# A change to a kernel

A Trainium2 kernel in Tile for eight cores. Each change is traced through the code before it is run; then its result is given, and at the end why.

## The inputs

From the reference program:

~~~python
D_MODEL = 1024
BATCH = 1
SEQ = 256
DEPTH = 2
CHUNK = 64
D_FF = 2816
MIX_W = 256
N_BRANCH = 4
S5_GROUPS = 16
S5_GROUP_CH = MIX_W // S5_GROUPS
S5_STATE = 64
POOL_WINDOWS = (2, 4, 8, 16)
POOL_GROUP_CH = MIX_W // len(POOL_WINDOWS)
RW_HEAD = 64
RW_HEADS = MIX_W // RW_HEAD
RW_W_RANK = 64
RW_A_RANK = 64
RW_G_RANK = 128
RW_GN_EPS = 64e-5
CONV_W = 3
NORM_EPS = 1e-6
SPLIT_POINTS = tuple(MIX_W * i for i in range(1, 9))
IN_WIDTH = 8 * MIX_W + N_BRANCH * D_MODEL
kernel_name = 'hybrid_gated_s5_pool_rwkv7_shortconv_macaron'
~~~

The reference program's inputs, by name, type and shape, before any split over the cores:

~~~text
x: bfloat16 [1, 256, 1024]
ffn1_norm: bfloat16 [2, 1024]
ffn1_w_gate: bfloat16 [2, 1024, 2816]
ffn1_w_up: bfloat16 [2, 1024, 2816]
ffn1_w_down: bfloat16 [2, 2816, 1024]
mix_norm: bfloat16 [2, 1024]
w_in: bfloat16 [2, 1024, 6144]
s5_lambda_re: bfloat16 [2, 16, 64]
s5_lambda_im: bfloat16 [2, 16, 64]
s5_log_dt: bfloat16 [2, 16]
s5_b_re: bfloat16 [2, 16, 64, 16]
s5_b_im: bfloat16 [2, 16, 64, 16]
s5_c_re: bfloat16 [2, 16, 16, 64]
s5_c_im: bfloat16 [2, 16, 16, 64]
s5_d: bfloat16 [2, 256]
s5_w_glu: bfloat16 [2, 256, 256]
pool_w: bfloat16 [2, 4, 64, 64]
pool_scale: bfloat16 [2, 256]
rwkv_mu_rkv: bfloat16 [2, 3, 256]
rwkv_mu_wag: bfloat16 [2, 3, 1024]
rwkv_w0: bfloat16 [2, 256]
rwkv_w1: bfloat16 [2, 1024, 64]
rwkv_w2: bfloat16 [2, 64, 256]
rwkv_a0: bfloat16 [2, 256]
rwkv_a1: bfloat16 [2, 1024, 64]
rwkv_a2: bfloat16 [2, 64, 256]
rwkv_g1: bfloat16 [2, 1024, 128]
rwkv_g2: bfloat16 [2, 128, 256]
rwkv_k_k: bfloat16 [2, 256]
rwkv_k_a: bfloat16 [2, 256]
rwkv_r_k: bfloat16 [2, 4, 64]
rwkv_ln_w: bfloat16 [2, 256]
rwkv_ln_b: bfloat16 [2, 256]
conv_w: bfloat16 [2, 3, 256]
w_branch: bfloat16 [2, 4, 256, 1024]
w_out: bfloat16 [2, 1024, 1024]
ffn2_norm: bfloat16 [2, 1024]
ffn2_w_gate: bfloat16 [2, 1024, 2816]
ffn2_w_up: bfloat16 [2, 1024, 2816]
ffn2_w_down: bfloat16 [2, 2816, 1024]
final_norm: bfloat16 [1024]
~~~

## The kernel

This version passes the check below. Parts that the changes do not touch are left out, as marked.

~~~python
import math
import numpy as np
import ml_dtypes
import concourse.bass as bass
from concourse import mybir
BF = mybir.dt.bfloat16
F32 = mybir.dt.float32
ACT = mybir.ActivationFunctionType
ALU = mybir.AluOpType
MULT, ADD, SUB, MAX = ALU.mult, ALU.add, ALU.subtract, ALU.max
D, S, F, L = 1024, 256, 2816, 2
FC = F // 8
KAPPA = 0.5 * math.exp(-0.5)
BIG = 2.0 ** 40
LNBIG = 40.0 * math.log(2.0)
MAGIC = 1.5 * 2.0 ** 23
def input_shard_spec():
    c8 = ("core_a", "core_b", "hbm")
    return {
        "ffn1_w_gate": (None, None, c8), "ffn1_w_up": (None, None, c8), "ffn1_w_down": (None, c8, None),
        "ffn2_w_gate": (None, None, c8), "ffn2_w_up": (None, None, c8), "ffn2_w_down": (None, c8, None),
        "x": (None, c8, None),
# ... lines 23 to 29 left out
def _const_tables():
# ... lines 31 to 46 left out
    MA = [strict, incl, incl]
    cols = [ident, iota, strict, m8t, m8n, l128n] + lv + MA
    ct = np.concatenate(cols, 1).astype(ml_dtypes.bfloat16)
    pw = np.zeros((4, 256, 256), np.float32)
    ss = np.arange(256)[:, None]
    tt = np.arange(256)[None, :]
    for g, w in enumerate((2, 4, 8, 16)):
        pw[g] = ((ss <= tt) & (ss > tt - w)) / np.minimum(tt + 1, w) - (ss == tt)
    return ct, pw.astype(ml_dtypes.bfloat16)
def kernel(tc, ins, outs):
    nc = tc.nc
    out = outs[0]
    G = [list(range(8))]
    pin = [False]
    class Ordered:
        def __init__(self, eng):
            self.eng = eng
        def __getattr__(self, name):
            f = getattr(self.eng, name)
            if not callable(f):
                return f
            def call(*a, **k):
                r = f(*a, **k)
                if pin[0] and hasattr(r, "ins"):
                    tc.keep_in_program_order(r)
                return r
            return call
    V, A, P = Ordered(nc.vector), Ordered(nc.scalar), Ordered(nc.gpsimd)
    class T:
        @staticmethod
        def matmul(*a, **k):
            return tc.keep_in_program_order(nc.tensor.matmul(*a, **k))
        @staticmethod
        def transpose(*a, **k):
            return tc.keep_in_program_order(nc.tensor.transpose(*a, **k))
# ... lines 82 to 88 left out
    oth0 = head * 64 + (1 - half) * 32
    from contextlib import ExitStack
    with ExitStack() as es:
        cp = es.enter_context(tc.sbuf_pool(name="consts", bufs=1))
        wp = es.enter_context(tc.sbuf_pool(name="wts", bufs=2))
        mp = es.enter_context(tc.sbuf_pool(name="mixw", bufs=1))
        xp = es.enter_context(tc.sbuf_pool(name="xch", bufs=1))
        kp = es.enter_context(tc.sbuf_pool(name="work", bufs=1))
        pp = es.enter_context(tc.psum_pool(name="pp", bufs=4))
        pq_ = es.enter_context(tc.psum_pool(name="pq", bufs=3))
        pw_ = es.enter_context(tc.psum_pool(name="pw", bufs=1))
        def ps(shape=(128, 512), dt=F32, name="ps"):
            return pp.tile(list(shape), dt, tag="ps", name=name)
        def psb(shape=(128, 512), dt=F32, name="psb"):
            return pq_.tile(list(shape), dt, tag="psb", name=name)
        wps = pw_.tile([128, 512], F32, tag="psw", name="wps")
        def wt(shape, dt, name):
            return kp.tile(list(shape), dt, tag=ALIAS.get(name, name), name=name)
        ALIAS = {f"sn{j}": f"sm{j}" for j in range(4)}
        ALIAS.update(ph="sm0", rd="sm1", mt0="lp", th="th", zz="zz")
        rbuf = [xp.tile([128, 2, 8, 128], BF, name=f"rbuf{i}") for i in range(2)]
        hbuf = [xp.tile([128, 8, 256], BF, name=f"hbuf{i}") for i in range(2)]
        ybuf = [[xp.tile([128, 2, 256], BF, name=f"yb{l}_{g}") for g in range(4)] for l in range(L)]
        xr = cp.tile([32, 1024], BF, name="xr")
        nc.sync.dma_start(out=xr[:], in_=ins["x"][0])
        ct = cp.tile([128, ct_np.shape[1] - 384], BF, name="ct")
        idt = cp.tile([128, 384], BF, name="idt")
        nc.scalar.dma_start(out=idt[:], in_=ct_d[:, 0:384])
        o = [0]
        def col(n):
            o[0] += n
            return ct[:, o[0] - n:o[0]]
# ... lines 121 to 126 left out
        MA = col(384).rearrange("p (a t) -> p a t", a=3)
        gr_ = cp.tile([56, 128], BF, name="gr_")
# ... lines 129 to 131 left out
        mur = cp.tile([48, 128], BF, name="mur")
        SHARED = ("gw", "la", "lb", "stk", "rkv", "glu", "s5z", "s5b")
        def src8(src, n=8):
            return src.to_broadcast([1, n])
        def hold(dst, src):
            P.tensor_copy(dst, src)
        def load_mix_a(l, src):
            w = s5w[l]
            def mt(shape, dt, name):
                tag = name if name in SHARED else f"{name}{l}"
                return mp.tile(list(shape), dt, tag=tag, name=f"{name}{l}")
            win = ins["w_in"][l].rearrange("(k p) c -> p k c", p=128)
            rkv = mt([128, 8, 256], BF, "rkv")
            raw = mp.tile([128, 8, 256], BF, tag="lraw", name="lraw")
# ... lines 146 to 162 left out
            def prep_lora():
                for j, (a, b) in enumerate(((0, 64), (64, 128), (128, 256))):
                    P.tensor_tensor(lb[:, :, a:b], raw[:, :, a:b], muf[:, l, j, :].unsqueeze(2).to_broadcast([128, 8, b - a]), MULT)
                V.tensor_tensor(la[:], raw[:], lb[:], SUB)
# ... lines 167 to 176 left out
            def prep_pv():
                V.tensor_copy(pv[0:64, 0:8], pvb[:, :, l])
                V.tensor_scalar(pv[0:64, 8:10], pv[0:64, 0:2], 0.5, None, MULT)
                V.tensor_scalar(pv[0:64, 10:11], pv[0:64, 3:4], -0.5, 1.0, MULT, ADD)
                V.tensor_scalar(pv[0:64, 11:12], pv[0:64, 3:4], 0.5, None, MULT)
                V.tensor_scalar(pv[0:64, 12:15], pv[0:64, 5:8], -1.0, 1.0, MULT, ADD)
                V.tensor_copy(pv[64:128, 0:15], pv[0:64, 0:15])
                V.tensor_scalar(brk[:], blk2[:], pv[:, 4:5], None, MULT)
# ... lines 185 to 191 left out
        def load_mix_b(l, src):
            w = s5w[l]
            def mt(shape, dt, name):
                tag = name if name in SHARED else f"{name}{l}"
                return mp.tile(list(shape), dt, tag=tag, name=f"{name}{l}")
# ... lines 197 to 202 left out
            def prep_sv():
                V.tensor_copy(svf[:], svb[:, :, l])
                for j in range(3):
                    V.tensor_scalar(cd[:, j, :], ident[0:32, 0:32], svf[:, 2 + j:3 + j], None, MULT)
# ... lines 207 to 223 left out
            def prep_glu():
                for q in range(2):
                    for j in range(2):
                        P.tensor_copy(glp[:, q, j, :].rearrange("p (r i) -> p r i", r=8),
                                      glu[:, q, :].rearrange("p (r j i) -> p j r i", r=8, j=2)[:, j])
# ... lines 229 to 234 left out
        def load_s5(l, w):
            def mt(shape, dt, name):
                return mp.tile(list(shape), dt, tag=f"{name}{l}", name=f"{name}{l}")
            f = mt([128, 24], F32, "s5f")
            def c(k):
                return f[:, k:k + 1]
            def prep_a():
                V.tensor_copy(f[:, 0:3], s5p[:, :, l])
                A.activation(c(3), c(2), ACT.Exp)
                V.tensor_tensor(c(4), c(0), c(3), MULT)
                A.activation(c(5), c(4), ACT.Exp)
# ... lines 246 to 302 left out
        def load_ffn(nm, l, src=None):
            g = wp.tile([128, 8, FC], BF, tag="wg", name="wg")
            u = wp.tile([128, 8, FC], BF, tag="wu", name="wu")
            d = wp.tile([128, 3, 1024], BF, tag="wd", name="wd")
# ... lines 307 to 319 left out
        ones = cp.tile([128, 128], BF, name="ones")
        V.memset(ones[:], 1.0)
        mhalf = cp.tile([128, 2], F32, name="mhalf")
        V.memset(mhalf[:], -0.5)
        cst = cp.tile([128, 4], F32, name="cst")
# ... lines 325 to 327 left out
        dum = cp.tile([1, 2], F32, name="dum")
        o1f = cp.tile([128, 128], F32, name="o1f")
        V.memset(o1f[:], 1.0)
        shp = [cp.tile([128, 129], F32, name=f"shp{j}") for j in range(2)]
        shp2 = cp.tile([64, 257], F32, name="shp2")
# ... lines 333 to 335 left out
        cz = cp.tile([32, 258], BF, name="cz")
        V.memset(cz[:, 0:2], 0.0)
        cp2 = cp.tile([128, 129], F32, name="cp2")
        V.memset(cp2[:, 0:1], 0.0)
        blk2 = cp.tile([128, 2], BF, name="blk2")
# ... lines 341 to 343 left out
        fil = cp.tile([128, 512], BF, name="fil")
        V.memset(fil[:], 0.0)
        identf = cp.tile([128, 128], F32, name="identf")
# ... lines 347 to 349 left out
        s5p = cp.tile([128, 3, 2], BF, name="s5p")
# ... lines 351 to 354 left out
        s5b = cp.tile([128, 2, 2, 16], BF, name="s5b")
        s5c = cp.tile([32, 2, 2, 128], BF, name="s5c")
# ... lines 357 to 362 left out
        svb = cp.tile([32, 5, 2], BF, name="svb")
# ... lines 364 to 367 left out
        gnf = cp.tile([128, 56], F32, name="gnf")
        muf = cp.tile([128, 2, 3, 8], BF, name="muf")
        pvb = cp.tile([64, 8, 2], BF, name="pvb")
# ... lines 371 to 376 left out
        lnb = cp.tile([128, 2, 2, 64], BF, name="lnb")
# ... lines 378 to 381 left out
        pwt = cp.tile([128, 2, 256], BF, name="pwt")
        nc.sync.dma_start(out=pwt[:], in_=pw_d[bass.ds(head, 1), :, :].rearrange("a (b p) t -> p (a b) t", p=128))
        xt = cp.tile([128, 8, 32], F32, name="xt")
        NSEM = 1 + 6 * 3 + L * 4
        all_out = [t[:] for t in rbuf + hbuf] + [t[:] for l in range(L) for t in ybuf[l]]
        with tc.collective(replica_groups=G, shared_outs=all_out, sems=NSEM) as cc:
            si = [0]
            hi = [0]
            def nsem():
                si[0] += 1
                return cc.sems[si[0] - 1]
            def gather(dst, src):
                s = nsem()
                inc = cc.remote_dma_broadcast_einops(dst[:], src[:], remote_sem=s, repeat="R p f -> S p R f")
                cc.wait_inc(s, inc, acquire=[dst[:]])
            def warm(lhsT, n):
                for _ in range(n):
                    T.matmul(wps[:], lhsT=lhsT, rhs=fil[:], start=True, stop=True)
            def preload(func, src):
                A.activation(dum[0:1, 0:1], src, func, scale=0.0, bias=cst[0:1, 2:3])
            def norm(gi, nxt):
                sq = wt([128, 8, 32], BF, "sq")
                xg = wt([128, 8, 32], F32, "xg")
                pst = ps([128, 32], F32, "pst")
                for hh in range(2):
                    ks = slice(4 * hh, 4 * hh + 4)
                    A.activation(sq[:, ks], xt[:, ks], ACT.Square)
                    P.tensor_tensor(xg[:, ks], xt[:, ks], gnf[:, gi + 4 * hh:gi + 4 * hh + 4].unsqueeze(2).to_broadcast([128, 4, 32]), MULT)
                    for k in range(4 * hh, 4 * hh + 4):
                        T.matmul(pst[:], lhsT=ones[:], rhs=sq[:, k, :], start=(k == 0), stop=(k == 7))
                warm(sq[:, 4:8, :].rearrange("p k s -> p (k s)"), 3)
                ms = wt([128, 32], F32, "ms")
                A.activation(ms[:], pst[:], ACT.Sqrt, scale=1.0 / D, bias=cst[:, 0:1])
                rs = wt([128, 32], F32, "rs")
                V.reciprocal(rs[:], ms[:])
                if nxt is not None:
                    preload(nxt, ms[0:1, 0:1])
                hn = kp.tile([128, 8, 32], BF, tag="hn", name="hn")
                V.tensor_tensor(hn[:], xg[:], rs[:].unsqueeze(1).to_broadcast([128, 8, 32]), MULT)
                return hn
            def norm_gather(gi, nxt):
                hn = norm(gi, nxt)
                warm(hn[:, 0:4, :].rearrange("p k s -> p (k s)"), 5)
                hb = hbuf[hi[0] % 2]
                hi[0] += 1
                s = nsem()
                inc = cc.remote_dma_broadcast_einops(hb[:], hn[:].rearrange("p k s -> p (k s)"), remote_sem=s, repeat="R p f -> S p R f")
                cc.wait_inc(s, inc, acquire=[hb[:]])
                return hb
            ri = [0]
            def push_reduce(mm, scale):
# ... lines 433 to 435 left out
                for hh in range(2):
                    pt = kp.tile([128, 8, 4, 32], BF, tag=f"part{hh}", name=f"part{hh}")
# ... lines 438 to 457 left out
            def ffn(hb, wts, mid=()):
# ... lines 459 to 461 left out
                for c in range(3):
# ... lines 463 to 472 left out
                    sg = kp.tile([128, 256], F32, tag="sg", name="sg")
# ... lines 474 to 480 left out
                def mm(b):
                    if b >= 6:
                        pd = ps([128, 256], F32, f"pd{b}")
                        for c in range(2):
                            T.matmul(pd[:], lhsT=d[:, c, 128 * b:128 * b + 128], rhs=act[:, c, :], start=(c == 0), stop=False)
                    else:
                        pd = pds[b]
                    T.matmul(pd[:], lhsT=d[0:96, 2, 128 * b:128 * b + 128], rhs=act[0:96, 2, :], start=False, stop=True)
                    return pd[:]
                push_reduce(mm, 0.5)
            def proj(dst, wt_, c0, m, hb, last=True):
                for k in range(8):
                    T.matmul(dst, lhsT=wt_[:, k, c0:c0 + m], rhs=hb[:, :, 32 * k:32 * k + 32], start=(k == 0), stop=(last and k == 7))
            def proj_shift(dst, wt_, c0, m, hb):
                d3 = dst.rearrange("p (r s) -> p r s", r=8)
                for k in range(8):
                    T.matmul(d3[:, :, 1:32], lhsT=wt_[:, k, c0:c0 + m], rhs=hb[:, :, 32 * k:32 * k + 31], start=False, stop=False)
                    T.matmul(d3[:, 1:8, 0:1], lhsT=wt_[:, k, c0:c0 + m], rhs=hb[:, 0:7, 32 * k + 31:32 * k + 32], start=False, stop=(k == 7))
            def bcast_y(l, g, src):
                s = nsem()
                dst = ybuf[l][g]
                inc = cc.remote_dma_broadcast_einops(dst[:], src[:], remote_sem=s, repeat="R (j i) f -> S (R i) j f", sizes={"j": 2})
                cc.wait_inc(s, inc, acquire=[dst[:]])
            def mixer(l, hb, w):
                pv = w["pv"]
                def pc(j, p=slice(0, 128)):
                    return pv[p, j:j + 1]
                H = (slice(0, 64), slice(64, 128))
                TQ = (slice(0, 128), slice(128, 256))
                sv = {}
                pin[0] = True
                late = []
                def defer(n, fn):
                    late.append([n, fn])
                def background():
                    svf = w["svf"]
                    pst = psb([128, 256], F32, "pstk")
                    sv["pst"] = pst
                    for k in range(8):
                        T.matmul(pst[:], lhsT=w["stk"][:, k, :], rhs=hb[:, :, 32 * k:32 * k + 32], start=(k == 0), stop=(k == 7))
                        yield
                    ua = wt([32, 256], BF, "ua")
                    stks = wt([128, 256], F32, "stks")
                    sv["stks"] = stks
                    sv["e_ua"] = lambda: A.copy(ua[:], pst[0:32, :])
                    sv["e_stk"] = lambda: A.copy(stks[:], pst[:])
                    pvu = psb([128, 256], F32, "pvu")
                    for k in range(8):
                        T.matmul(pvu[:], lhsT=w["rkv"][:, k, 128:256], rhs=hb[:, :, 32 * k:32 * k + 32], start=(k == 0), stop=(k == 7))
                        yield
                    vv = wt([64, 256], BF, "vv")
                    ubs = wt([64, 256], BF, "ubs")
                    def e_pvu():
                        A.activation(shp2[:, 1:257], pvu[0:64, :], ACT.Copy, scale=pc(7, H[0]))
                        A.copy(ubs[:], pvu[64:128, :])
                        V.scalar_tensor_tensor(vv[:], pvu[0:64, :], pc(14, H[0]), shp2[:, 0:256], MULT, ADD)
                    sv["e_pvu"] = e_pvu
                    pbu = psb([128, 2, 256], F32, "pbu")
                    cs = w["cs"]
                    cos, sin = cs[:, 0, :], cs[:, 1, :]
                    m = [wt([128, 256], F32, f"sm{j}") for j in range(4)]
                    bus = wt([128, 2, 256], F32, "bus")
                    def e_bus():
                        A.copy(bus[:], pbu[:])
                        P.tensor_tensor(m[0][:], bus[:, 0, :], cos, MULT)
                        P.tensor_tensor(m[1][:], bus[:, 1, :], sin, MULT)
                        P.tensor_tensor(m[0][:], m[0][:], m[1][:], ADD)
                        P.tensor_tensor(m[2][:], bus[:, 1, :], cos, MULT)
                        P.tensor_tensor(m[3][:], bus[:, 0, :], sin, MULT)
                        P.tensor_tensor(m[2][:], m[2][:], m[3][:], SUB)
                    sv["e_bus"] = e_bus
                    gr = wt([128, 256], F32, "gr")
                    gi = wt([128, 256], F32, "gi")
                    mg = w["mag"].to_broadcast([128, 256])
                    n = [wt([128, 256], F32, f"sn{j}") for j in range(4)]
                    hr = wt([128, 256], BF, "hr")
                    him = wt([128, 256], BF, "him")
                    def s5_scan():
                        V.tensor_tensor_scan(gr[:], mg, m[0][:], 0.0, MULT, ADD)
                        V.tensor_tensor_scan(gi[:], mg, m[2][:], 0.0, MULT, ADD)
                        P.tensor_tensor(n[0][:], gr[:], cos, MULT)
                        P.tensor_tensor(n[1][:], gi[:], sin, MULT)
                        P.tensor_tensor(hr[:], n[0][:], n[1][:], SUB)
                        P.tensor_tensor(n[2][:], gi[:], cos, MULT)
                        P.tensor_tensor(n[3][:], gr[:], sin, MULT)
                        P.tensor_tensor(him[:], n[2][:], n[3][:], ADD)
                    sv["s5"] = s5_scan
                    for j in range(2):
                        T.matmul(pbu[:, j, :], lhsT=w["bt"][:, j, :], rhs=ua[:], start=True, stop=True)
                        yield
                    plg = psb([128, 256], F32, "plg")
                    d3 = plg[:].rearrange("p (r s) -> p r s", r=8)
# ... lines 573 to 580 left out
                    defer(3, lambda: A.activation(lgs[:], plg[:], ACT.Tanh, scale=0.5))
                    pvt = psb([128, 2, 64], BF, "pvt")
                    for q in range(2):
                        T.transpose(pvt[:, q, :], vv[:, TQ[q]], ident[0:64, 0:64])
                    vt = wt([128, 2, 64], BF, "vt")
                    defer(3, lambda: A.copy(vt[:], pvt[:]))
                    sv["vt"] = vt
                    yield
                    pub = psb([128, 2, 64], BF, "pub")
                    for q in range(2):
                        T.transpose(pub[:, q, :], ubs[:, TQ[q]], ident[0:64, 0:64])
                    ubt = wt([128, 2, 64], BF, "ubt")
                    defer(3, lambda: A.copy(ubt[:], pub[:]))
                    yield
                    gth = wt([128, 4, 256], F32, "gth")
                    sv["gth"] = gth
                    def gate(g):
                        pgt = psb([128, 256], F32, "pgt")
                        for k in range(8):
                            T.matmul(pgt[:], lhsT=w["gw"][:, k, 128 * g:128 * g + 128], rhs=hb[:, :, 32 * k:32 * k + 32], start=(k == 0), stop=(k == 7))
                            yield
                        defer(3, lambda: A.activation(gth[:, g, :], pgt[:], ACT.Tanh, scale=0.5))
                    yield from gate(3)
                    pg = psb([128, 2, 64], F32, "pgg")
                    for q in range(2):
                        T.matmul(pg[:, q, :], lhsT=lgs[:, TQ[q]], rhs=w["lg2"][:], start=True, stop=False)
                        T.matmul(pg[:, q, :], lhsT=ones[:], rhs=w["lg2"][:], start=False, stop=True)
                    gsb = wt([128, 2, 64], F32, "gsb")
                    defer(3, lambda: A.copy(gsb[:], pg[:]))
                    sv["gsb"] = gsb
                    yield
                    ppl = psb([64, 256], F32, "ppl")
                    for q in range(2):
                        T.matmul(ppl[:], lhsT=ubt[:, q, :], rhs=pwt[:, q, :], start=(q == 0), stop=(q == 1))
                        yield
                    pl = wt([64, 256], BF, "pl")
                    defer(3, lambda: A.copy(pl[:], ppl[:]))
                    pcv = psb([32, 256], F32, "pcv")
                    for j in range(3):
                        T.matmul(pcv[:], lhsT=w["cd"][:, j, :], rhs=cz[:, j:j + 256], start=(j == 0), stop=(j == 2))
                        yield
                    yd = wt([32, 256], BF, "yd")
                    def e_yd():
                        V.tensor_tensor(yd[:], pcv[:], stks[64:96, :], MULT)
                        bcast_y(l, 3, yd[:])
                    defer(2, e_yd)
                    pyb = psb([32, 256], F32, "pyb")
                    T.matmul(pyb[:], lhsT=w["pw"][:], rhs=pl[:], start=True, stop=True)
                    yb = wt([32, 256], BF, "ybv")
                    def e_yb():
                        A.activation(yb[:], pyb[:], ACT.Copy, scale=svf[:, 1:2])
                        bcast_y(l, 1, yb[:])
                    defer(2, e_yb)
                    yield
                    pys = psb([32, 256], F32, "pys")
                    T.matmul(pys[:], lhsT=w["ctt"][:, 0, :], rhs=hr[:], start=True, stop=False)
                    T.matmul(pys[:], lhsT=w["ctt"][:, 1, :], rhs=him[:], start=False, stop=True)
                    uf = wt([32, 256], F32, "uf")
                    A.activation(uf[:], stks[0:32, :], ACT.Copy, scale=svf[:, 0:1])
                    ys = wt([32, 256], F32, "ys")
                    yq = wt([32, 256], F32, "yq")
                    ga = wt([32, 256], BF, "ga")
                    def g1():
                        V.tensor_tensor(ys[:], pys[:], uf[:], ADD)
                        V.scalar_tensor_tensor(yq[:], ys[:], 0.044715, ys[:], MULT, MULT)
                        V.scalar_tensor_tensor(yq[:], yq[:], 1.0, ys[:], ADD, MULT)
                        A.activation(yq[:], yq[:], ACT.Tanh, scale=0.7978845608028654)
                    def g3():
                        V.scalar_tensor_tensor(ga[:], yq[:], 1.0, ys[:], ADD, MULT)
                        bcast_y(l, 0, ga[:])
                    yield
                    defer(2, g1)
                    defer(5, g3)
                    yield from gate(1)
                    yield from gate(0)
                    yield from gate(2)
                def conv_in():
                    V.tensor_tensor(cz[:, 2:258], sv["pst"][96:128, :], sv["stks"][32:64, :], MULT)
                bg = background()
                def fill(n):
                    for _ in range(n):
                        end = next(bg, "end") == "end"
                        for e in list(late):
                            e[0] -= 1
                            if e[0] <= 0:
                                late.remove(e)
                                e[1]()
                        if end and not late:
                            break
                prk = ps([128, 256], F32, "prk")
                proj(prk[:], w["rkv"], 0, 128, hb)
                plw = ps([128, 256], F32, "plw")
                proj(plw[:], w["la"], 0, 128, hb, last=False)
                proj_shift(plw[:], w["lb"], 0, 128, hb)
                def lerp(j, src, dt):
                    s_ = shp[j]
                    z = wt([128, 128], dt, f"rkvs{j}")
                    A.activation(s_[H[0], 1:129], src[:, 0:128], ACT.Copy, scale=pc(5 + j, H[0]))
                    A.activation(s_[H[1], 0:129], src[:, 127:256], ACT.Copy, scale=pc(5 + j, H[0]))
                    for q in range(2):
                        V.scalar_tensor_tensor(z[H[q], :], src[:, TQ[q]], pc(12 + j, H[0]), s_[H[q], 0:128], MULT, ADD)
                    return z
                kk_ = lerp(1, prk[64:128, :], F32)
                k2 = wt([128, 128], BF, "k2")
                A.activation(k2[:], kk_[:], ACT.Square, scale=pc(2))
                psn = ps([128, 2], F32, "psn")
                T.matmul(psn[:], lhsT=k2[:], rhs=blk2[:], start=True, stop=True)
# ... lines 688 to 692 left out
                V.tensor_copy(rb2[:], r2[:].unsqueeze(2).to_broadcast([128, 2, 64]))
                fill(8)
                lw = wt([128, 256], BF, "lw")
                A.activation(lw[0:64], plw[0:64], ACT.Tanh)
                V.tensor_copy(lw[64:128], plw[64:128])
                fill(1)
                sv["e_ua"]()
                pz = [ps([128, 128], F32, f"pz{j}") for j in range(2)]
                for j in range(2):
                    for q in range(2):
                        T.matmul(pz[j][H[q], :], lhsT=w["l2"][H[j], :], rhs=lw[H[j], TQ[q]], start=True, stop=True)
                thw = wt([128, 128], F32, "thw")
                A.activation(thw[:], pz[0][:], ACT.Tanh, scale=0.5, bias=pc(8))
                V.tensor_tensor_scan(cp2[:, 1:129], thw[:], o1f[:], 0.0, ADD, ADD)
                tha = wt([128, 128], F32, "tha")
                A.activation(tha[:], pz[1][:], ACT.Tanh, scale=0.5, bias=pc(9))
                b1 = wt([128, 128], F32, "b1")
                V.scalar_tensor_tensor(b1[:], tha[:], 1.0, kk_[:], ADD, MULT)
                pr2 = ps([128, 128], F32, "pr2b")
                T.matmul(pr2[:], lhsT=rb2[:].rearrange("p q c -> p (q c)"), rhs=identf[:], start=True, stop=True)
                bb = wt([128, 128], F32, "bbv")
                V.scalar_tensor_tensor(bb[:], b1[:], pc(2), pr2[:], MULT, MULT)
                ep = wt([128, 129], F32, "ep")
                en = wt([128, 128], F32, "en")
                A.activation(ep[:], cp2[:], ACT.Exp, scale=-KAPPA)
                A.activation(en[:], cp2[:, 1:129], ACT.Exp, scale=KAPPA, bias=cst[:, 1:2])
                AR = wt([128, 2, 128], BF, "AR")
                Bt = wt([128, 128], BF, "Bt")
                Kt = wt([128, 128], BF, "Kt")
                Bt2 = wt([128, 128], BF, "Bt2")
                Kt2 = wt([128, 128], BF, "Kt2")
                V.scalar_tensor_tensor(AR[:, 0, :], kk_[:], pc(2), ep[:, 0:128], MULT, MULT)
                V.tensor_tensor(Bt[:], bb[:], en[:], MULT)
                fill(9)
                sv["e_bus"]()
                kf = wt([128, 128], F32, "kf")
                A.activation(kf[:], tha[:], ACT.Identity, scale=pc(11), bias=pc(10))
                sv["e_stk"]()
                pN = []
                for q in range(2):
                    p_ = ps([128, 2, 128], F32, f"pN{q}")
                    T.matmul(p_[:, 0, :], lhsT=Bt[H[q]], rhs=AR[H[q], 0, :], start=True, stop=True)
                    T.matmul(p_[:, 1, :], lhsT=AR[H[q], 0, :], rhs=Bt[H[q]], start=True, stop=True)
                    pN.append(p_)
                QQ = []
                for q in range(2):
# ... lines 739 to 744 left out
                NL = []
                def lvl(i):
                    t_ = wt([128, 2, 128], BF, f"NL{i}")
                    V.tensor_tensor(t_[:], NTd[:], lvm[i].unsqueeze(1).to_broadcast([128, 2, 128]), MULT)
                    NL.append(t_)
                lvl(0)
                k32 = wt([128, 128], F32, "k32")
                P.tensor_tensor(k32[:], kk_[:], kf[:], MULT)
                P.tensor_tensor(Kt[:], k32[:], en[:], MULT)
                def ar(q):
                    return AR[H[q]].rearrange("p a t -> p (a t)")
                def ev(q, dst, src):
                    if q == 0:
                        V.tensor_copy(dst, src)
                    else:
                        A.copy(dst, src)
                N2, Yq, N4, XX = [None] * 2, [None] * 2, [None] * 2, [None] * 2
                fill(4)
                for q in range(2):
                    n, nt = QQ[q]
                    pq = ps([128, 2, 128], F32, f"pq{q}")
                    T.matmul(pq[:, 0, :], lhsT=nt, rhs=n, start=True, stop=True)
                    T.matmul(pq[:, 1, :], lhsT=n, rhs=nt, start=True, stop=True)
                    N2[q] = wt([128, 2, 128], BF, f"N2{q}")
                    ev(q, N2[q][:], pq[:])
                for i in range(1, 4):
                    lvl(i)
                A128 = wt([128, 128], BF, "A128")
                V.tensor_tensor(A128[:], pN[1][:, 1, :], l128n, MULT)
                dcy = ep[0:64, 128:129]
                A.activation(Bt2[H[1]], Bt[H[0]], ACT.Copy, scale=dcy)
                sv["e_pvu"]()
                fill(3)
                for q in range(2):
                    n, nt = QQ[q]
# ... lines 780 to 785 left out
                    T.matmul(py[:, 1, :], lhsT=n, rhs=ident, start=False, stop=False)
                    T.matmul(py[:, 1, :], lhsT=ident, rhs=N2[q][:, 1, :], start=False, stop=False)
                    T.matmul(py[:, 1, :], lhsT=N2[q][:, 0, :], rhs=nt, start=False, stop=True)
                    p4 = ps([128, 128], F32, f"p4{q}")
                    T.matmul(p4[:], lhsT=N2[q][:, 0, :], rhs=N2[q][:, 1, :], start=True, stop=True)
                    Yq[q] = wt([128, 2, 128], BF, f"Y{q}")
                    ev(q, Yq[q][:], py[:])
                    N4[q] = wt([128, 128], BF, f"N4{q}")
                    ev(q, N4[q][:], p4[:])
                rr = lerp(0, prk[0:64, :], F32)
                V.tensor_tensor(AR[:, 1, :], rr[:], ep[:, 1:129], MULT)
                rk = wt([128, 128], BF, "rk")
                P.tensor_tensor(rk[:], rr[:], k32[:], MULT)
                A.activation(Kt2[H[1]], Kt[H[0]], ACT.Copy, scale=dcy)
                fill(2)
                def merge(q, X, Pm, nm, need_x=True):
                    first = Pm is None
                    px = ps([128, 2, 128], F32, f"px{q}")
                    Xn = wt([128, 2, 128], BF, nm)
                    if need_x:
                        T.matmul(px[:, 0, :], lhsT=ident, rhs=X[:, 0, :], start=True, stop=False)
                        T.matmul(px[:, 0, :], lhsT=N4[q][:] if first else X[:, 1, :], rhs=X[:, 0, :] if first else Pm, start=False, stop=True)
                    T.matmul(px[:, 1, :], lhsT=ident, rhs=X[:, 1, :], start=True, stop=False)
                    T.matmul(px[:, 1, :], lhsT=X[:, 0, :] if first else Pm, rhs=N4[q][:] if first else X[:, 1, :], start=False, stop=True)
                    if need_x:
                        ev(q, Xn[:], px[:])
                    else:
                        ev(q, Xn[:, 1, :], px[:, 1, :])
                    return Xn
                for q in range(2):
                    XX[q] = merge(q, Yq[q], None, f"Xa{q}")
                    fill(2)
                conv_in()
                sv["s5"]()
                def pairs_a():
                    p_ = psb([128, 3, 128], F32, "pka")
                    T.matmul(p_[:, 0:2, :], lhsT=Kt[H[0]], rhs=ar(0), start=True, stop=True)
                    T.matmul(p_[:, 2, :], lhsT=Bt[H[0]], rhs=AR[H[0], 1, :], start=True, stop=True)
                    t_ = wt([128, 3, 128], BF, "SA")
                    V.tensor_tensor(t_[:], p_[:], MA, MULT)
                    sv["SA"] = t_
                def pairs_b():
                    p_ = psb([128, 3, 128], F32, "pkb")
                    T.matmul(p_[:, 0:2, :], lhsT=Kt[H[1]], rhs=ar(1), start=True, stop=True)
                    T.matmul(p_[:, 2, :], lhsT=Bt[H[1]], rhs=AR[H[1], 1, :], start=True, stop=True)
                    t_ = wt([128, 3, 128], BF, "SB")
                    V.tensor_tensor(t_[:], p_[:], MA, MULT)
                    sv["SB"] = t_
                def pairs_c():
                    p_ = psb([128, 4, 128], F32, "pkc")
                    T.matmul(p_[:, 0:2, :], lhsT=Kt2[H[1]], rhs=ar(1), start=True, stop=True)
                    T.matmul(p_[:, 2, :], lhsT=Bt2[H[1]], rhs=AR[H[1], 1, :], start=True, stop=True)
                    T.matmul(p_[:, 3, :], lhsT=AR[H[1], 0, :], rhs=Bt2[H[1]], start=True, stop=True)
                    t_ = wt([128, 4, 128], BF, "SC")
                    A.activation(t_[:], p_[:], ACT.Copy, scale=BIG)
                    sv["SC"] = t_
                def rhs():
                    vt, SA, SB, SC = sv["vt"], sv["SA"], sv["SB"], sv["SC"]
                    p_ = psb([128, 2, 64], F32, "prhs")
                    T.matmul(p_[:, 0, :], lhsT=SA[:, 0, :], rhs=vt[:, 0, :], start=True, stop=True)
                    T.matmul(p_[:, 1, :], lhsT=SC[:, 0, :], rhs=vt[:, 0, :], start=True, stop=False)
                    T.matmul(p_[:, 1, :], lhsT=SB[:, 0, :], rhs=vt[:, 1, :], start=False, stop=True)
                    R = wt([128, 2, 64], BF, "RR")
                    A.copy(R[:], p_[:])
                    sv["R"] = R
                def bonus():
                    pbo = psb([128, 2], F32, "pbo")
                    T.matmul(pbo[:], lhsT=rk[:], rhs=w["brk"][:], start=True, stop=True)
                    bon = wt([128, 2], F32, "bon")
                    A.copy(bon[:], pbo[:])
                    bv = wt([128, 2, 64], F32, "bv")
                    vt, gsb = sv["vt"], sv["gsb"]
                    for q in range(2):
                        V.scalar_tensor_tensor(bv[:, q, :], vt[:, q, :], bon[:, q:q + 1], lnb[:, 1, l, :], MULT, ADD)
                    pgb = wt([128, 2, 64], F32, "pgb")
                    P.tensor_tensor(pgb[:], gsb[:], bv[:], MULT)
                    lgw = wt([128, 2, 64], F32, "lgw")
                    P.tensor_tensor(lgw[:], gsb[:], lnb[:, 0, l, :].unsqueeze(1).to_broadcast([128, 2, 64]), MULT)
                    sv["pgb"], sv["lgw"] = pgb, lgw
                extra = [pairs_a, pairs_c, pairs_b, rhs]
                for i in range(3):
                    Pms = []
                    for q in range(2):
                        pm = ps([128, 128], F32, f"pm{q}")
                        T.matmul(pm[:], lhsT=NL[i][:, q, :], rhs=XX[q][:, 0, :], start=True, stop=True)
                        Pm = wt([128, 128], BF, f"Pm{q}{i % 2}")
                        A.copy(Pm[:], pm[:])
                        Pms.append(Pm)
                        fill(1)
                    if extra:
                        extra.pop(0)()
                    for q in range(2):
                        XX[q] = merge(q, XX[q], Pms[q][:], f"X{'ba'[i % 2]}{q}", need_x=(i < 2))
                        fill(2)
                for e in extra:
                    e()
                SA, SB, SC, R, vt = sv["SA"], sv["SB"], sv["SC"], sv["R"], sv["vt"]
                XT = [XX[q][:, 1, :] for q in range(2)]
                Ys, Us = [], []
# ... lines 885 to 888 left out
                T.matmul(pys1[:, 64:192], lhsT=XT[1], rhs=SC[:, 3, :], start=True, stop=True)
                for q, p_ in ((0, pys0), (1, pys1)):
                    y_ = wt([128, 64 + 128 * q], BF, f"Ys{q}")
                    ev(q, y_[:], p_[:])
                    Ys.append(y_)
                ph_ = ps([128, 128], F32, "phh")
                T.matmul(ph_[:], lhsT=ident, rhs=ident, start=True, stop=False)
                T.matmul(ph_[:], lhsT=A128[:], rhs=XT[1], start=False, stop=True)
                IH = wt([128, 128], BF, "IH")
                V.tensor_copy(IH[:], ph_[:])
                fill(2)
                Pm_ = []
                for q in range(2):
                    pm = ps([128, 64], F32, f"pms{q}")
                    T.matmul(pm[:], lhsT=NL[3][:, q, :], rhs=Ys[q][:, 0:64], start=True, stop=True)
                    Pm = wt([128, 64], BF, f"Ps{q}")
                    ev(q, Pm[:], pm[:])
                    Pm_.append(Pm)
                fill(2)
                bonus()
                pwt_ = ps([128, 128], F32, "pwt_")
                T.matmul(pwt_[:], lhsT=Ys[1][:, 64:192], rhs=IH[:], start=True, stop=True)
                for q in range(2):
                    pu = ps([128, 64], F32, f"pu{q}")
                    T.matmul(pu[:], lhsT=ident, rhs=Ys[q][:, 0:64], start=True, stop=False)
                    T.matmul(pu[:], lhsT=XT[q], rhs=Pm_[q][:], start=False, stop=True)
                    u_ = wt([128, 64], BF, f"Us{q}")
                    ev(q, u_[:], pu[:])
                    Us.append(u_)
                WT = wt([128, 128], BF, "WT")
                A.copy(WT[:], pwt_[:])
                fill(4)
                U1 = Us[0]
                pu2 = ps([128, 64], F32, "pu2")
                T.matmul(pu2[:], lhsT=ident, rhs=Us[1][:], start=True, stop=False)
                T.matmul(pu2[:], lhsT=WT[:], rhs=U1[:], start=False, stop=True)
                U2 = wt([128, 64], BF, "U2")
                V.tensor_copy(U2[:], pu2[:])
                po = [ps([128, 64], F32, f"po{q}") for q in range(2)]
                T.matmul(po[0][:], lhsT=SA[:, 1, :], rhs=vt[:, 0, :], start=True, stop=False)
                T.matmul(po[0][:], lhsT=SA[:, 2, :], rhs=U1[:], start=False, stop=True)
# ... lines 930 to 933 left out
                yc = wt([32, 256], BF, "yc")
                pgb, lgw = sv["pgb"], sv["lgw"]
                y1s, rvs = [], []
                for q in range(2):
                    bst = wt([128, V.BN_STATS_DIM], F32, f"bst{q}")
                    bag = wt([128, V.BN_AGGR_DIM], F32, f"bag{q}")
                    V.bn_stats(bst[:], po[q][:])
                    V.bn_aggr(bag[:], bst[:])
                    V.tensor_scalar(bag[:, 1:2], bag[:, 1:2], 64e-5, None, ADD)
                    rv = wt([128, 1], F32, f"rv{q}")
                    P.tensor_tensor(rv[:], bag[:, 1:2], mhalf[:, 0:1], ALU.pow)
                    y1 = wt([128, 64], F32, f"y1{q}")
                    V.scalar_tensor_tensor(y1[:], po[q][:], bag[:, 0:1], lgw[:, q, :], SUB, MULT)
                    y1s.append(y1)
                    rvs.append(rv)
                fill(8)
                for q in range(2):
                    yt = wt([128, 64], BF, f"yt{q}")
                    V.scalar_tensor_tensor(yt[:], y1s[q][:], rvs[q][:], pgb[:, q, :], MULT, ADD)
                    pyt = ps([32, 128], BF, f"pyt{q}")
                    T.transpose(pyt[:], yt[:, 0:32], ident)
                    A.copy(yc[:, 128 * q:128 * q + 128], pyt[:])
                bcast_y(l, 2, yc[:])
                fill(1000)
                gth = sv["gth"]
                wb = w["wb"]
                wo = w["wo"]
# ... lines 961 to 963 left out
                def branch(g, dst, src):
                    pb = ps([128, 256], F32, "pbr")
                    for q in range(2):
                        T.matmul(pb[:], lhsT=wb[:, g, q, :], rhs=src[:, q, :], start=(q == 0), stop=(q == 1))
                    V.scalar_tensor_tensor(dst, gth[:, g, :], 1.0, pb[:], ADD, MULT)
                def m3_part(b):
                    pd = (ps if b not in (3, 4, 5) else psb)([128, 256], F32, f"pd{b}")
                    T.matmul(pd[:], lhsT=wo[:, 128 * b:128 * b + 128], rhs=m3[:], start=True, stop=False)
                    return pd
                branch(3, tmp[3][:], ybuf[l][3])
                branch(1, tmp[1][:], ybuf[l][1])
                V.tensor_tensor(tmp[3][:], tmp[3][:], tmp[1][:], ADD)
                V.tensor_scalar(tmp[3][:], tmp[3][:], 2.0, None, MULT)
                pgl = psb([128, 2, 256], F32, "pgl")
                ga8 = ybuf[l][0]
                for j in range(2):
# ... lines 980 to 982 left out
                tg = wt([128, 2, 256], F32, "tg")
                A.activation(tg[:], pgl[:], ACT.Tanh, scale=0.25)
                ya = wt([128, 2, 256], BF, "ya")
                V.scalar_tensor_tensor(ya[:], tg[:], 1.0, ga8[:], ADD, MULT)
                branch(0, tmp[0][:], ya)
                V.scalar_tensor_tensor(m3[:], tmp[0][:], 0.5, tmp[3][:], MULT, ADD)
                warm(ones[:], 3)
                preload(ACT.Sqrt, tg[0:1, 0, 0:1])
                pds = [m3_part(b) for b in range(6)]
                branch(2, m2[:], ybuf[l][2])
                def mm(b):
                    pd = pds[b] if b < 6 else m3_part(b)
                    T.matmul(pd[:], lhsT=wo[:, 128 * b:128 * b + 128], rhs=m2[:], start=False, stop=True)
                    return pd[:]
# ... lines 997 to 1007 left out
            GI = {(0, 0): 0, (0, 1): 8, (1, 0): 16, (1, 1): 24, (2, 0): 32, (2, 1): 40}
# ... lines 1009 to 1017 left out
            def h1(hb):
                return hb[0:1, 0, 0:1]
# ... lines 1020 to 1045 left out
~~~

## The check

Each version is built for the chip and then run in the instruction-level simulator with its race detector on. The run must end, and the outputs must be finite and agree with the reference within bounds. A version can fail by a data race, a semaphore race, a deadlock, NaN or inf, wrong values, a read of memory that it has not written, or a refusal by the build. The simulator fills memory that was never written with NaN and refuses most reads of bytes that still belong to an earlier tile. Tile gives a tile its slot at its first write; tiles of one tag take their slots in the order in which the code first writes them, while other ready work may be reordered; a deadlock over slots is found when the kernel is built.

## Change 1, to the kernel above

~~~diff
--- before.py
+++ after.py
@@ -95,13 +95,11 @@
         xp = es.enter_context(tc.sbuf_pool(name="xch", bufs=1))
         kp = es.enter_context(tc.sbuf_pool(name="work", bufs=1))
         pp = es.enter_context(tc.psum_pool(name="pp", bufs=4))
-        pq_ = es.enter_context(tc.psum_pool(name="pq", bufs=3))
-        pw_ = es.enter_context(tc.psum_pool(name="pw", bufs=1))
+        pq_ = es.enter_context(tc.psum_pool(name="pq", bufs=4))
         def ps(shape=(128, 512), dt=F32, name="ps"):
             return pp.tile(list(shape), dt, tag="ps", name=name)
         def psb(shape=(128, 512), dt=F32, name="psb"):
             return pq_.tile(list(shape), dt, tag="psb", name=name)
-        wps = pw_.tile([128, 512], F32, tag="psw", name="wps")
         def wt(shape, dt, name):
             return kp.tile(list(shape), dt, tag=ALIAS.get(name, name), name=name)
         ALIAS = {f"sn{j}": f"sm{j}" for j in range(4)}
@@ -395,6 +393,7 @@
                 inc = cc.remote_dma_broadcast_einops(dst[:], src[:], remote_sem=s, repeat="R p f -> S p R f")
                 cc.wait_inc(s, inc, acquire=[dst[:]])
             def warm(lhsT, n):
+                wps = psb([128, 512], F32, "wps")
                 for _ in range(n):
                     T.matmul(wps[:], lhsT=lhsT, rhs=fil[:], start=True, stop=True)
             def preload(func, src):
@@ -523,7 +522,11 @@
                     stks = wt([128, 256], F32, "stks")
                     sv["stks"] = stks
                     sv["e_ua"] = lambda: A.copy(ua[:], pst[0:32, :])
-                    sv["e_stk"] = lambda: A.copy(stks[:], pst[:])
+                    uf = wt([32, 256], F32, "uf")
+                    def e_stk():
+                        A.copy(stks[:], pst[:])
+                        A.activation(uf[:], pst[0:32, :], ACT.Copy, scale=svf[:, 0:1])
+                    sv["e_stk"] = e_stk
                     pvu = psb([128, 256], F32, "pvu")
                     for k in range(8):
                         T.matmul(pvu[:], lhsT=w["rkv"][:, k, 128:256], rhs=hb[:, :, 32 * k:32 * k + 32], start=(k == 0), stop=(k == 7))
@@ -623,34 +626,33 @@
                     def e_yd():
                         V.tensor_tensor(yd[:], pcv[:], stks[64:96, :], MULT)
                         bcast_y(l, 3, yd[:])
-                    defer(2, e_yd)
+                    sv["e_yd"] = e_yd
+                    pys = psb([32, 256], F32, "pys")
+                    T.matmul(pys[:], lhsT=w["ctt"][:, 0, :], rhs=hr[:], start=True, stop=False)
+                    T.matmul(pys[:], lhsT=w["ctt"][:, 1, :], rhs=him[:], start=False, stop=True)
+                    ys = wt([32, 256], F32, "ys")
+                    yq = wt([32, 256], F32, "yq")
+                    ga = wt([32, 256], BF, "ga")
+                    def g1():
+                        V.tensor_tensor(ys[:], pys[:], uf[:], ADD)
+                    def g2():
+                        V.scalar_tensor_tensor(yq[:], ys[:], 0.044715, ys[:], MULT, MULT)
+                    def g3():
+                        V.scalar_tensor_tensor(yq[:], yq[:], 1.0, ys[:], ADD, MULT)
+                        A.activation(yq[:], yq[:], ACT.Tanh, scale=0.7978845608028654)
+                    def g4():
+                        V.scalar_tensor_tensor(ga[:], yq[:], 1.0, ys[:], ADD, MULT)
+                        bcast_y(l, 0, ga[:])
+                    sv["g"] = [g1, g2, g3, g4]
+                    yield
                     pyb = psb([32, 256], F32, "pyb")
                     T.matmul(pyb[:], lhsT=w["pw"][:], rhs=pl[:], start=True, stop=True)
                     yb = wt([32, 256], BF, "ybv")
                     def e_yb():
                         A.activation(yb[:], pyb[:], ACT.Copy, scale=svf[:, 1:2])
                         bcast_y(l, 1, yb[:])
-                    defer(2, e_yb)
+                    defer(3, e_yb)
                     yield
-                    pys = psb([32, 256], F32, "pys")
-                    T.matmul(pys[:], lhsT=w["ctt"][:, 0, :], rhs=hr[:], start=True, stop=False)
-                    T.matmul(pys[:], lhsT=w["ctt"][:, 1, :], rhs=him[:], start=False, stop=True)
-                    uf = wt([32, 256], F32, "uf")
-                    A.activation(uf[:], stks[0:32, :], ACT.Copy, scale=svf[:, 0:1])
-                    ys = wt([32, 256], F32, "ys")
-                    yq = wt([32, 256], F32, "yq")
-                    ga = wt([32, 256], BF, "ga")
-                    def g1():
-                        V.tensor_tensor(ys[:], pys[:], uf[:], ADD)
-                        V.scalar_tensor_tensor(yq[:], ys[:], 0.044715, ys[:], MULT, MULT)
-                        V.scalar_tensor_tensor(yq[:], yq[:], 1.0, ys[:], ADD, MULT)
-                        A.activation(yq[:], yq[:], ACT.Tanh, scale=0.7978845608028654)
-                    def g3():
-                        V.scalar_tensor_tensor(ga[:], yq[:], 1.0, ys[:], ADD, MULT)
-                        bcast_y(l, 0, ga[:])
-                    yield
-                    defer(2, g1)
-                    defer(5, g3)
                     yield from gate(1)
                     yield from gate(0)
                     yield from gate(2)
@@ -723,7 +725,7 @@
                 Kt2 = wt([128, 128], BF, "Kt2")
                 V.scalar_tensor_tensor(AR[:, 0, :], kk_[:], pc(2), ep[:, 0:128], MULT, MULT)
                 V.tensor_tensor(Bt[:], bb[:], en[:], MULT)
-                fill(9)
+                fill(15)
                 sv["e_bus"]()
                 kf = wt([128, 128], F32, "kf")
                 A.activation(kf[:], tha[:], ACT.Identity, scale=pc(11), bias=pc(10))
@@ -792,11 +794,6 @@
                     ev(q, Yq[q][:], py[:])
                     N4[q] = wt([128, 128], BF, f"N4{q}")
                     ev(q, N4[q][:], p4[:])
-                rr = lerp(0, prk[0:64, :], F32)
-                V.tensor_tensor(AR[:, 1, :], rr[:], ep[:, 1:129], MULT)
-                rk = wt([128, 128], BF, "rk")
-                P.tensor_tensor(rk[:], rr[:], k32[:], MULT)
-                A.activation(Kt2[H[1]], Kt[H[0]], ACT.Copy, scale=dcy)
                 fill(2)
                 def merge(q, X, Pm, nm, need_x=True):
                     first = Pm is None
@@ -815,8 +812,13 @@
                 for q in range(2):
                     XX[q] = merge(q, Yq[q], None, f"Xa{q}")
                     fill(2)
+                rr = lerp(0, prk[0:64, :], F32)
+                V.tensor_tensor(AR[:, 1, :], rr[:], ep[:, 1:129], MULT)
+                rk = wt([128, 128], BF, "rk")
+                P.tensor_tensor(rk[:], rr[:], k32[:], MULT)
+                A.activation(Kt2[H[1]], Kt[H[0]], ACT.Copy, scale=dcy)
+                sv["s5"]()
                 conv_in()
-                sv["s5"]()
                 def pairs_a():
                     p_ = psb([128, 3, 128], F32, "pka")
                     T.matmul(p_[:, 0:2, :], lhsT=Kt[H[0]], rhs=ar(0), start=True, stop=True)
@@ -841,7 +843,7 @@
                     sv["SC"] = t_
                 def rhs():
                     vt, SA, SB, SC = sv["vt"], sv["SA"], sv["SB"], sv["SC"]
-                    p_ = psb([128, 2, 64], F32, "prhs")
+                    p_ = ps([128, 2, 64], F32, "prhs")
                     T.matmul(p_[:, 0, :], lhsT=SA[:, 0, :], rhs=vt[:, 0, :], start=True, stop=True)
                     T.matmul(p_[:, 1, :], lhsT=SC[:, 0, :], rhs=vt[:, 0, :], start=True, stop=False)
                     T.matmul(p_[:, 1, :], lhsT=SB[:, 0, :], rhs=vt[:, 1, :], start=False, stop=True)
@@ -896,7 +898,8 @@
                 T.matmul(ph_[:], lhsT=A128[:], rhs=XT[1], start=False, stop=True)
                 IH = wt([128, 128], BF, "IH")
                 V.tensor_copy(IH[:], ph_[:])
-                fill(2)
+                sv["g"][0]()
+                fill(3)
                 Pm_ = []
                 for q in range(2):
                     pm = ps([128, 64], F32, f"pms{q}")
@@ -904,7 +907,9 @@
                     Pm = wt([128, 64], BF, f"Ps{q}")
                     ev(q, Pm[:], pm[:])
                     Pm_.append(Pm)
-                fill(2)
+                sv["e_yd"]()
+                sv["g"][1]()
+                fill(3)
                 bonus()
                 pwt_ = ps([128, 128], F32, "pwt_")
                 T.matmul(pwt_[:], lhsT=Ys[1][:, 64:192], rhs=IH[:], start=True, stop=True)
@@ -917,6 +922,7 @@
                     Us.append(u_)
                 WT = wt([128, 128], BF, "WT")
                 A.copy(WT[:], pwt_[:])
+                sv["g"][2]()
                 fill(4)
                 U1 = Us[0]
                 pu2 = ps([128, 64], F32, "pu2")
@@ -946,7 +952,9 @@
                     V.scalar_tensor_tensor(y1[:], po[q][:], bag[:, 0:1], lgw[:, q, :], SUB, MULT)
                     y1s.append(y1)
                     rvs.append(rv)
-                fill(8)
+                    if q == 0:
+                        sv["g"][3]()
+                fill(10)
                 for q in range(2):
                     yt = wt([128, 64], BF, f"yt{q}")
                     V.scalar_tensor_tensor(yt[:], y1s[q][:], rvs[q][:], pgb[:, q, :], MULT, ADD)
~~~

### Trace

1. Hunks in order.
   - Pools: the `pw` pool and permanent `wps` go, and `pq` has 4 bufs.
   - `warm`: takes a `psb` tile per call.
   - `e_stk`: also writes `uf` from `pst[0:32]`.
   - `background`: `e_yd` and the s5 tail become explicit calls (`sv["e_yd"]`, `sv["g"]`), `pys` comes before `pyb`, and `e_yb` gets `defer(3)`.
   - `fill(9)` becomes `fill(15)`.
   - The `rr`/`AR[:, 1]`/`rk`/`Kt2` block moves below the first merges, and `s5` goes before `conv_in`.
   - `prhs` moves from `psb` to `ps`.
   - `g[0..3]` and `e_yd` are placed in the tail, with fills of 3, 3, 4 and 10.

2. PSUM space. Before, 4+3+1 tiles; after, 4+4. Each tile is padded to one bank, so 8 banks of 8. It fits exactly.

3. Is an unread `wps` a slot leak? Its only accessors are the n matmuls of one `warm` call, all `start=True`, in PE order. Its release depends on those alone. In the mixer tail `psb` holds `pd3`, `pd4`, `pd5` at most, and `warm(ones[:], 3)` comes before them, so a fourth slot remains even for a later call. `pgl` is read by the `tg` activation, which waits on nothing later. Parts of `ffn` and `push_reduce` are left out. Their `psb` use fitted 3 slots before, and now one more exists for `wps`. No leak appears.

4. Generator calls, by number. `fill(8)` makes calls 1–8 (`pst`), `fill(1)` call 9 (`pvu`, k=0). `fill(15)` makes 10–24: 10–16 finish `pvu`, 17–18 are `pbu`, and 19 onward is `plg`. The eight lines after `d3` are left out, so their yields are not shown. An 8-step projection plus an 8-step shift, as in `proj` and `proj_shift`, would give 16 yields, 19–34. That reading is an inference.

5. Is `vv` transposed before `e_pvu` writes it? `e_pvu` runs after `fill(4)`, now after call 28 instead of 22. With 16 yields the transposes `T.transpose(pvt[:, q, :], vv[:, TQ[q]], ...)` are in call 35, after it. With only 8 yields they would fall in call 27, a read of unwritten bytes. The printed lines show no such early read, so this remains a residual risk resting on left-out lines.

6. Slots early on. At call 19 `plg` is written before `e_bus`. Live are `pst`, `pvu`, `pbu`, `plg`: four of four, where three slots would not have done. `e_bus` frees `pbu` after 24, and `e_pvu` frees `pvu` after 28. `pst` stays until `conv_in`, after call 37. At 35 and 36 `pvt` and `pub` take the free slots from the pool.

7. Call 37 starts `pgt` of `gate(3)` with `pst`, `plg`, `pvt`, `pub` all live. Does this close a cycle? `lgs` and `vt` were deferred by 3 in call 35 and are decremented in the same call, so they run in call 37, after the matmul in text. They are ACT instructions reading `plg` and `pvt`, both complete. ACT's earlier work, such as the `XX[1]` copy, needs only PE work before call 36. ACT therefore frees a slot without `pgt`. No cycle.

8. Middle calls. `fill(3)` reaches 31, `fill(2)` 33, the two merges 37. The loop i=0 uses 38–39, then `pka`, then 40–43. i=1 uses 44–45, `pkc`, 46–49. i=2 uses 50–51, `pkb`, 52–55. Gate 3 occupies 37–44, `pgg` 45, `ppl` 46–47, `pcv` 48–50, `pys` 51, `pyb` 52, gate 1 53–60, gate 0 61–68, gate 2 69–76.
   - At 46: `pgt`, `pgg`, `pkc`, `ppl`. `pkc` is emptied at once by ACT; `pgt` and `pgg` are emptied in 47.
   - At 48: `ppl`, `pcv`. `pl` empties `ppl` in 50, before `pyb` reads `pl` in 52.
   - At 52: `pcv`, `pys`, `pkb`, `pyb`. At 53 the gate tile needs one slot, and `pkb` is freed by the `SB` product on V, which waits on nothing at or after call 53.
   - `e_yb` runs in call 54. `prhs` in `ps` adds no demand here.

9. Do the held tiles `pcv` and `pys` get freed without later PE work? `sv["g"][0]()` follows `V.tensor_copy(IH[:], ph_[:])`, and `e_yd` follows the `Ps` copies. PE instructions before those have slots as counted. `sv["g"]` and `sv["e_yd"]` are defined in call 51, before their use after 55. Afterwards `fill(3)` gives 56–58, then 59–61; gate 0 at 61 and `pbo` find slots.

10. `ps` with `prk` held longer. `lerp(0, prk[0:64, :], F32)` now follows both merges. `pN1` was freed by `A128`. `py` and `p4` are emptied by `ev` directly, so `px0` and `px1` have three rotating slots. The lerp's ACT instructions follow `A.copy` of `XX[1]`, which needs only earlier PE work. `prhs`, emptied by the `RR` copy, precedes `pys0`. No cycle.

11. Moved data. `AR[:, 1, :]` is first read by `ar(0)` in `pairs_a`, and `Kt2` by `pairs_c`; both come after the new place. `rk` is read in `bonus`. `N2`, `Y` and the merges read only `AR[:, 0, :]` products. `hr` and `him` are written by `s5` after 37 and read by `pys` in 51. `cz` is written after 37 and read in 48. `gsb` is written in 47, before `bonus` after 61. Every producer precedes its reader.

12. `uf`: `svf` is bound at the start of `background`, and `e_stk` runs after call 24. `prep_sv` is printed, its call site left out. ACT reads PSUM, and the value equals the old `stks[0:32]` scaled in fp32. `ys` has one PSUM input, as the Trainium skill's PSUM page requires for VectorE.

13. Semaphores. In each layer `bcast_y` still calls `nsem` four times: order 1, 3, 0, 2. `NSEM` is unchanged, every core runs the same order, and each branch names its own `ybuf`. `g4` sends `ga` after its V write. `branch` runs after all four. No increment is shared.

14. s5 chain. `g2` and `g3` compute yq = ys(1+0.044715·ys²) and the tanh, then `g4` forms `ga`. It is the old formula, split, with each engine's own order kept by `pin`.

15. Weighing. No printed line gives a fault. The riskiest new access is `pgt` in call 37 with four live tiles, closed by `defer(3, lambda: A.activation(lgs[:], plg[:], ...))`. The unseen yield count beside `plg` is the main doubt. The forecast is a pass.

Verdict before the run: it passes the check (chance of passing: 77 in 100).

### Result

The version passed the check.

## Why change 1 passed

A near version deadlocked:

~~~text
concourse.bass_interp.DeadlockException: Deadlock detected!
Tile prhs_991 (needed by I-992, InstMatmult from kernel.py::78) is waiting for a slot of tag 'psb' of pool 'pq' (bufs=4); all of that tag's slots are held by pcv_949, pgt_982, pyb_979, pys_963.
If the tiles on a line above must be live at the same time, raise bufs= for their tag or give some of them another tag.
Core 0, ins I-993, InstMatmult from kernel.py::78 deadlocked waiting for instruction I-992, InstMatmult from kernel.py::78 to start in instruction I-993
Core 0, ins I-994, InstMatmult from kernel.py::78 deadlocked waiting for instruction I-993, InstMatmult from kernel.py::78 to start in instruction I-994
[cut]
~~~

From that version to this one:

~~~diff
--- before.py
+++ after.py
@@ -652,5 +652,5 @@
                         A.activation(yb[:], pyb[:], ACT.Copy, scale=svf[:, 1:2])
                         bcast_y(l, 1, yb[:])
-                    sv["e_yb"] = e_yb
+                    defer(3, e_yb)
                     yield
                     yield from gate(1)
@@ -844,5 +844,5 @@
                 def rhs():
                     vt, SA, SB, SC = sv["vt"], sv["SA"], sv["SB"], sv["SC"]
-                    p_ = psb([128, 2, 64], F32, "prhs")
+                    p_ = ps([128, 2, 64], F32, "prhs")
                     T.matmul(p_[:, 0, :], lhsT=SA[:, 0, :], rhs=vt[:, 0, :], start=True, stop=True)
                     T.matmul(p_[:, 1, :], lhsT=SC[:, 0, :], rhs=vt[:, 0, :], start=True, stop=False)
@@ -908,4 +908,5 @@
                     ev(q, Pm[:], pm[:])
                     Pm_.append(Pm)
+                sv["e_yd"]()
                 sv["g"][1]()
                 fill(3)
@@ -954,6 +955,4 @@
                     if q == 0:
                         sv["g"][3]()
-                sv["e_yd"]()
-                sv["e_yb"]()
                 fill(10)
                 for q in range(2):
~~~

The weakest place is tag `psb`, with four slots. PE runs in program order, so a tile that PE must first write can only get a slot whose reader does not itself need later PE work.

When the near version reaches `rhs`, the message shows the slots held by `pcv`, `pgt`, `pyb` and `pys`. Each release sits behind `prhs`:
- `pcv`: `e_yd` came after the statistics of `po`.
- `pyb`: `e_yb` came just after `e_yd`.
- `pys`: `g1` follows the copy of `ph_`, whose matmuls come after `prhs`.
- `pgt`: gate 1 is unfinished.

So `prhs` waits for PE work queued behind itself.

Here `p_ = ps([128, 2, 64], F32, "prhs")` takes the other tag, and `defer(3, e_yb)` empties `pyb` by call 54, before `rhs`. By count, either line alone opens a slot for `prhs`; neither was run singly. The moved `sv["e_yd"]()` frees `pcv` before `bonus()`. With `e_yd` and `e_yb` both left late, `pcv`, `pyb` and two `pgt` tiles would meet `pbo` next; not run. The kernel before the change deferred all these readers to nearby fills. The slot rule comes from the message and the stated check, the PE order from class `T`, which passes each matmul and transpose to `tc.keep_in_program_order`, and from the Trainium skill's TensorE page, which has matmuls run in program order. The pass is a simulator result only.

On a chip. No chip run of this version is shown, and a pass in the simulator leaves that open.

The trace in hindsight. The forecast was right. Steps 8 and 9 decided it: they count the held tiles, put `prhs` in `ps`, and show `pcv` and `pys` freed without later PE work. The message's four holders match that count.

Step 6 is false in "three slots would not have done": the ACT copy in `e_bus` needs only earlier PE work and frees `pbu`, so `plg` would wait and then proceed; not run. Step 15's ranking of `pgt` in call 37 as riskiest is a judgement that the near version does not bear out: it got past that write and blocked at `prhs`, which this version gives another tag.

Step 4's 16 yields were inferred, since the lines that hold them are left out; the message's single `pgt` beside `pys` and `pyb` fits them, and the pass settles step 5's doubt about `vv`. Steps 3, 10 and 12 also rested partly on left-out lines.

To carry over. When readers of PSUM tiles are moved later than other first writes of the same tag, list the tiles held at each such write and check that for at least one of them no reader needs PE work queued behind that write.
